# A change to a kernel

A Trainium2 kernel in Tile. Each change is traced through the code before it is run; then its result is given, and at the end why.

## The inputs

From the reference program:

~~~python
D_MODEL = 1024
BATCH = 1
SEQ = 256
DEPTH = 2
GRID_W = 64
CTX_LEN = 256
EPS = 1e-6
ROPE_THETA = 10000.0
ROT_DIM = 32
Q_BLOCK = 128
DA_HEADS = 6
DA_DIM = ROT_DIM
DA_VDIM = 2 * DA_DIM
DA_W = DA_HEADS * DA_VDIM
MLA_HEADS = 6
MLA_Q_RANK = 256
MLA_KV_RANK = 128
MLA_NOPE = 64
MLA_ROPE = ROT_DIM
MLA_VDIM = 64
MLA_W = MLA_HEADS * MLA_VDIM
HG_HEADS = 4
HG_KDIM = 128
HG_VDIM = 64
HG_CHUNK = 64
HG_KW = HG_HEADS * HG_KDIM
HG_VW = HG_HEADS * HG_VDIM
FORGET_FLOOR = 1e-30
D_MIX = DA_W + MLA_W + HG_VW
D_IN = 3 * DA_W + MLA_Q_RANK + MLA_KV_RANK + MLA_ROPE + 3 * HG_KW + 2 * HG_VW
D_FF = 4 * D_MODEL
N_MOD = 6
kernel_name = 'hybrid_parallel_group_dit_block'
_drawn_inputs = setup_inputs
def setup_inputs(seed: int = 0) -> dict:
    key = jax.random.key(seed)
    ks = jax.random.split(key, 24)
    f32 = jnp.float32
    def nrm(k, shape, scale):
        return jax.random.normal(k, shape, f32) * scale
    return {
        'x': nrm(ks[0], (BATCH, SEQ, D_MODEL), 1.0),
        'c': nrm(ks[1], (BATCH, D_MODEL), 1.0),
        'ctx': nrm(ks[2], (BATCH, CTX_LEN, D_MODEL), 1.0),
        'c_ctx': nrm(ks[3], (D_MODEL,), 1.0),
        'w_mod': nrm(ks[4], (DEPTH, D_MODEL, N_MOD * D_MODEL), 0.5 * D_MODEL ** -0.5),
        'b_mod': nrm(ks[5], (DEPTH, N_MOD * D_MODEL), 0.01),
        'g_mix': 1.0 + nrm(ks[6], (DEPTH, D_MODEL), 0.05),
        'g_mlp': 1.0 + nrm(ks[7], (DEPTH, D_MODEL), 0.05),
        'w_in': nrm(ks[8], (DEPTH, D_MODEL, D_IN), D_MODEL ** -0.5),
        'w_out': nrm(ks[9], (DEPTH, D_MIX, D_MODEL), D_MIX ** -0.5),
        'da_lambda': nrm(ks[10], (DEPTH, 4, DA_DIM), 0.1),
        'da_subln_g': 1.0 + nrm(ks[11], (DEPTH, DA_VDIM), 0.05),
        'mla_g_cq': 1.0 + nrm(ks[12], (DEPTH, MLA_Q_RANK), 0.05),
        'mla_g_ckv': 1.0 + nrm(ks[13], (DEPTH, MLA_KV_RANK), 0.05),
        'mla_w_uq': nrm(ks[14], (DEPTH, MLA_Q_RANK, MLA_HEADS * (MLA_NOPE + MLA_ROPE)), MLA_Q_RANK ** -0.5),
        'mla_w_ukv': nrm(ks[15], (DEPTH, MLA_KV_RANK, MLA_HEADS * (MLA_NOPE + MLA_VDIM)), MLA_KV_RANK ** -0.5),
        'hg_lower_bounds': 1.0 + nrm(ks[16], (2, DEPTH, HG_KW), 0.1),
        'hg_norm_g': 1.0 + nrm(ks[17], (DEPTH, HG_VDIM), 0.05),
        'w_ff1': nrm(ks[18], (DEPTH, D_MODEL, D_FF), D_MODEL ** -0.5),
        'w_ff2': nrm(ks[19], (DEPTH, D_FF, D_MODEL), D_FF ** -0.5),
        'g_final': 1.0 + nrm(ks[20], (D_MODEL,), 0.05),
    }
def setup_inputs(seed=0):
    import zlib
    import numpy as np
    out = dict(_drawn_inputs(seed))
    spreads = {}
    factors = {'g_mix': 3.174,
     'da_lambda': 5.566,
     'da_subln_g': 5.664,
     'mla_g_cq': 8.0,
     'mla_g_ckv': 8.0,
     'hg_lower_bounds': 8.0,
     'hg_norm_g': 8.0}
    for name, (base, spread) in spreads.items():
        noise = np.random.default_rng([zlib.crc32(name.encode()), seed]).standard_normal(out[name].shape)
        drawn = base * np.exp(spread * noise) if base else spread * noise
        out[name] = jnp.asarray(drawn.astype(out[name].dtype))
    for name, factor in factors.items():
        out[name] = (out[name] * factor).astype(out[name].dtype)
    return out
~~~

## The kernel

This version passes the check below. Parts that the changes do not touch are left out, as marked.

~~~python
import math
from contextlib import ExitStack
import numpy as np
import concourse.bass as bass
from concourse import mybir
from concourse._compat import with_exitstack
F32 = mybir.dt.float32
F32R = mybir.dt.float32r
I32 = mybir.dt.int32
U8 = mybir.dt.uint8
AF = mybir.ActivationFunctionType
ALU = mybir.AluOpType
AX = mybir.AxisListType
DM = 1024
NTOK = 512
KT = 8
DEPTH = 2
EPS = 1e-6
MAGIC = float(0x5F3759DF)
C_DAQ, C_DAK, C_DAV, C_CQ, C_CKV, C_KR, C_HQ, C_HZF, C_HZB, C_HV = (
    0, 384, 768, 1152, 1408, 1536, 1568, 2080, 2592, 3104)
def mix(t, m, base, nblk, two):
    p = t.ap[0]
    return bass.AP(t.tensor, t.offset + base, [[p[0], p[1]], [2 * m, nblk], [two, 2], [1, m]])
def mixT(t, m, base, nblk, two):
    p = t.ap[0]
    return bass.AP(t.tensor, t.offset + base, [[p[0], p[1]], [2 * m, nblk], [two, 2], [0, m]])
@with_exitstack
def net(ctx: ExitStack, tc, x, c, cx, c_ctx, w_mod, b_mod, g_mix, g_mlp, w_in, w_out, da_lambda, da_subln_g,
# ... lines 30 to 32 left out
    V, S, G, PE = nc.vector, nc.scalar, nc.gpsimd, nc.tensor
    const = ctx.enter_context(tc.tile_pool(name="const", bufs=1))
    wp = ctx.enter_context(tc.tile_pool(name="wp", bufs=1))
    ap_ = ctx.enter_context(tc.tile_pool(name="act", bufs=1))
    pp = ctx.enter_context(tc.tile_pool(name="pp", bufs=1, space=bass.MemoryType.PSUM))
    def psum(tag, shape=(128, 512)):
        return pp.tile(list(shape), F32, tag=tag, name=tag, bufs={"mm": 4, "sc": 2, "tp": 2}[tag])
    ident = const.tile([128, 128], F32, name="ident")
# ... lines 41 to 45 left out
    masks = const.tile([128, 5, 128], U8, name="masks")
# ... lines 47 to 59 left out
    ghg = const.tile([128, DEPTH, 64], F32, name="ghg")
    S.dma_start(out=csb[:, 0, :], in_=c[0].rearrange("(p k) -> p k", k=KT))
    S.dma_start(out=csb[:, 1, :], in_=c_ctx.rearrange("(p k) -> p k", k=KT))
    S.dma_start(out=ident, in_=k_ident)
    V.memset(scm, 0.0)
    V.memset(vec2, 0.0)
    S.dma_start(out=vec1[0:96, :], in_=b_mod.rearrange("l (i p) -> (l i) p", p=128))
    S.dma_start(out=vec1[96:112, :], in_=g_mix.rearrange("l (i p) -> (l i) p", p=128))
    S.dma_start(out=vec1[112:128, :], in_=g_mlp.rearrange("l (i p) -> (l i) p", p=128))
    S.dma_start(out=vec2[0:8, :], in_=g_final.rearrange("(i p) -> i p", p=128))
    S.dma_start(out=vec2[8:24, :], in_=hg_lb.rearrange("a l (i p) -> (a l i) p", p=128))
    S.dma_start(out=vec2[24:28, :], in_=g_cq.rearrange("l (i p) -> (l i) p", p=128))
    S.dma_start(out=vec2[28:30, :], in_=g_ckv)
# ... lines 73 to 76 left out
    S.activation(out=csg, in_=csb, func=AF.Sigmoid)
    V.tensor_mul(out=scm[:, :, 0:2].rearrange("p k r -> p r k"), in0=csg, in1=csb)
# ... lines 79 to 81 left out
        return wp.tile([128, 1024], F32, tag="raw", name="raw", bufs=4)
    def wunit(W, r0, nk, c0, ncol, extra=None):
        n = ncol + (extra[1] if extra else 0)
        raw = raw_tile()[:, 0:nk * n].rearrange("p (k f) -> p k f", k=nk)
# ... lines 86 to 90 left out
        wh = wp.tile([128, 1024], F32R, tag="wh", name="wh", bufs=3)[:, 0:nk * n].rearrange("p (k f) -> p k f", k=nk)
        wl = wp.tile([128, 1024], F32R, tag="wl", name="wl", bufs=3)[:, 0:nk * n].rearrange("p (k f) -> p k f", k=nk)
        S.copy(out=wh, in_=raw)
        V.tensor_sub(out=wl, in0=raw, in1=wh.bitcast(F32))
        return wh, wl
    def mm3(ps, lh, ll, rh, rl, start, stop):
        PE.matmul(ps, lh, rh, start=start, stop=False)
        PE.matmul(ps, lh, rl, start=False, stop=False)
        PE.matmul(ps, ll, rh, start=False, stop=stop)
    def lin_fm(W, r0, c0, ncol, nk, rhs, T, evac):
        per = min(nk, 1024 // ncol)
        nt = ncol // 128
        pss = [psum("mm") for _ in range(nt)]
        for k0 in range(0, nk, per):
            wh, wl = wunit(W, r0 + k0 * 128, per, c0, ncol)
            for i in range(nt):
                for k in range(per):
                    a, b = rhs(k0 + k)
                    cs = slice(128 * i, 128 * i + 128)
                    mm3(pss[i][:, 0:T], wh[:, k, cs], wl[:, k, cs], a, b, k0 + k == 0, k0 + k == nk - 1)
                if k0 + per == nk:
                    evac(i, pss[i][:, 0:T])
            yield
    def lin_tm(W, c0, ncol, extra, lhs, tiles, evac, nsel):
        n = ncol + (extra[1] if extra else 0)
        pss = {t: psum("mm") for t in tiles}
        for k0 in range(0, KT, 2):
            wh, wl = wunit(W, k0 * 128, 2, c0, ncol, extra)
            for t in tiles:
                w = nsel(t) if nsel else n
                for k in range(2):
                    a, b = lhs(k0 + k, t)
                    ps = pss[t][:, 0:w]
                    st, sp = k0 + k == 0, k0 + k == KT - 1
                    PE.matmul(ps, a, wh[:, k, 0:w], start=st, stop=False)
                    PE.matmul(ps, a, wl[:, k, 0:w], start=False, stop=False)
                    PE.matmul(ps, b, wh[:, k, 0:w], start=False, stop=sp)
                if k0 == KT - 2:
                    evac(t, pss[t])
            yield
    def rstd_small(ss, n, dim, tagp="rs"):
        mh = ap_.tile([128, 8], F32, tag="rs_m", name="rs_m", bufs=2)[:, 0:n]
        nh = ap_.tile([128, 8], F32, tag="rs_n", name="rs_n", bufs=2)[:, 0:n]
        y = ap_.tile([128, 8], F32, tag=tagp, name=tagp, bufs=4)[:, 0:n]
        t = ap_.tile([128, 8], F32, tag="rs_t", name="rs_t", bufs=2)[:, 0:n]
        V.tensor_scalar(out=mh, in0=ss, scalar1=1.0 / dim, scalar2=EPS, op0=ALU.mult, op1=ALU.add)
        V.tensor_scalar(out=y.bitcast(I32), in0=mh.bitcast(I32), scalar1=1, scalar2=None, op0=ALU.logical_shift_right)
        V.tensor_scalar(out=y.bitcast(I32), in0=y.bitcast(I32), scalar1=-1.0, scalar2=MAGIC, op0=ALU.mult, op1=ALU.add)
        V.tensor_scalar(out=nh, in0=mh, scalar1=-0.5, scalar2=None, op0=ALU.mult)
        for _ in range(3):
            V.tensor_mul(out=t, in0=y, in1=y)
            V.tensor_mul(out=t, in0=t, in1=nh)
            V.scalar_tensor_tensor(out=y, in0=t, scalar=1.5, in1=y, op0=ALU.add, op1=ALU.mult)
        return y
# ... lines 145 to 150 left out
        ps = psum("tp")
# ... lines 152 to 155 left out
    def sq_update(k, T0):
        T = NTOK - T0
# ... lines 158 to 165 left out
    def big_tile(nm):
        return wp.tile([128, KT, NTOK], F32R, tag="h", name=nm, bufs=2)
    def norm_mod(l, which, T0):
        T = NTOK - T0
        nt = T // 128
        ss = stats(acc_state["a"], nt)
# ... lines 172 to 190 left out
        ps = psum("mm")
# ... lines 192 to 202 left out
        V.tensor_copy(out=sb, in_=ps)
        tp = psum("tp")
# ... lines 205 to 219 left out
    def drain(g):
        for _ in g:
            pass
    g0 = mod_group(0, 0)
    for t in range(4):
# ... lines 225 to 227 left out
        for hf in range(2):
            tp = psum("sc")
# ... lines 230 to 238 left out
    tp = psum("tp")
    PE.transpose(tp[:, 0:128], vec1, ident)
    V.tensor_copy(out=vT1, in_=tp[:, 0:128])
    tp = psum("tp")
    PE.transpose(tp[:, 0:32], vec2, ident[0:32, 0:32])
    V.tensor_copy(out=vT2, in_=tp[:, 0:32])
    drain(g0)
    for tl, src in ((rot, k_rot), (cosT, k_cos), (sinT, k_sin), (krc, k_krc), (krs, k_krs)):
        S.dma_start(out=tl, in_=src)
    maskf = raw_tile()[:, 0:640].rearrange("p (m t) -> p m t", m=5)
    S.dma_start(out=maskf, in_=k_mask)
# ... lines 250 to 253 left out
    lv = lamv.rearrange("p l (a b) d -> p l a b d", b=2)
    V.tensor_mul(out=lp, in0=lv[:, :, :, 0, :], in1=lv[:, :, :, 1, :])
    V.tensor_reduce(out=ls, in_=lp, axis=AX.X, op=ALU.add)
    S.activation(out=ls, in_=ls, func=AF.Exp)
    V.tensor_sub(out=neglam, in0=ls[:, :, 1], in1=ls[:, :, 0])
    lam_init = [0.8 - 0.6 * math.exp(-0.3 * l) for l in range(DEPTH)]
    for l in range(DEPTH):
        V.tensor_scalar(out=neglam[:, l:l + 1], in0=neglam[:, l:l + 1], scalar1=-lam_init[l], scalar2=None, op0=ALU.add)
        V.tensor_scalar(out=gsub[:, l, :], in0=gsub[:, l, :], scalar1=1.0 - lam_init[l], scalar2=None, op0=ALU.mult)
    lbt = const.tile([128, 2, 2, 4], F32, name="lbt")
    lbm = const.tile([128, 2, 4], F32, name="lbm")
    lb1 = const.tile([128, 2, 4], F32, name="lb1")
    oml = const.tile([128, 2, 4], F32, name="oml")
    lbv = vT2[:, 8:24].rearrange("p (a l h) -> p a l h", a=2, l=2)
    V.tensor_max(out=lbm, in0=lbv[:, :, 0, :], in1=lbv[:, :, 1, :])
    for l in range(2):
        V.tensor_sub(out=lbt[:, :, l, :], in0=lbv[:, :, l, :], in1=lbm)
    S.activation(out=lbt, in_=lbt, func=AF.Exp)
    V.tensor_add(out=lbm, in0=lbt[:, :, 0, :], in1=lbt[:, :, 1, :])
    V.reciprocal(out=lbm, in_=lbm)
    for l in range(2):
        V.tensor_mul(out=lbt[:, :, l, :], in0=lbt[:, :, l, :], in1=lbm)
    V.tensor_add(out=lb1, in0=lbt[:, :, 0, :], in1=lbt[:, :, 1, :])
    V.tensor_sub(out=lb1, in0=lb1, in1=lbt[:, :, 0, :])
    V.tensor_scalar(out=oml, in0=lb1, scalar1=-1.0, scalar2=1.0, op0=ALU.mult, op1=ALU.add)
    sctx.close()
    def fill(n=1):
        while n > 0 and fillers:
            try:
                next(fillers[0])
                n -= 1
            except StopIteration:
                fillers.pop(0)
    def fill_end():
        if fillers and started:
            while started and fillers:
                fill(1)
    def fill_all():
        while fillers:
            fill(1)
    def layer(l):
        last = l == DEPTH - 1
        T0q = 256 if last else 0
        Tq = NTOK - T0q
# ... lines 298 to 312 stand in the diff
                return True
# ... lines 314 to 323 stand in the diff
            S.copy(out=dav[:, t, :], in_=ps[:, 0:384])
            if t < 2:
                V.tensor_copy(out=krt[:, t, :], in_=ps[:, 384:416])
            else:
                i = t - 2
                ks = dap.tile([128, 32], F32, tag="ks", name="ks", bufs=2)
# ... lines 330 to 337 left out
        def rope_evac(dst, ps, n):
            if n > 256:
                S.copy(out=dst[:, 0:n - 256], in_=ps[:, 0:n - 256])
            xr = dap.tile([128, 256], F32, tag="rx", name="rx", bufs=1)
            S.copy(out=xr, in_=ps[:, n - 256:n])
            rp = psum("tp")
            PE.matmul(rp[:, 0:256], rot, xr, start=True, stop=True)
            V.tensor_mul(out=dst[:, n - 256:n], in0=rp[:, 0:256], in1=sinT)
# ... lines 346 to 352 stand in the diff
                PE.transpose(tp[:, 128 * j:128 * j + 128], P[:, 128 * j:128 * j + 128], ident)
            PT = pool.tile([128, 512], F32, tag="PT", name="PT", bufs=2)
# ... lines 355 to 372 stand in the diff
                        j = 32 * (2 * h + cc)
                        ps = psum("mm")
                        PE.matmul(ps[:, 0:W], qT[j:j + 32, q0:q0 + 128], kT[j:j + 32, 0:W], start=True, stop=True)
                        V.tensor_reduce(out=mx[:, cc:cc + 1], in_=ps[:, 0:W], axis=AX.X, op=ALU.max)
# ... lines 377 to 383 stand in the diff
                    V.reciprocal(out=rc, in_=sm)
                    V.scalar_tensor_tensor(out=cf, in0=sm[:, 0:1], scalar=rc[:, 1:2], in1=neglam[:, l:l + 1],
# ... lines 386 to 392 stand in the diff
                        PE.matmul(op[:, 0:64], PT[:, 128 * j:128 * j + 128], dav[:, j, 64 * hd:64 * hd + 64],
# ... lines 394 to 601 stand in the diff
                k = k0 + i
                for r, a, b in streams:
                    V.scalar_tensor_tensor(out=xT[:, k, a:b], in0=ps[:, a - T0q:b - T0q],
                                           scalar=modT[l][:, r, gofs + k:gofs + k + 1], in1=xT[:, k, a:b],
                                           op0=ALU.mult, op1=ALU.add)
                if sq:
# ... lines 608 to 629 stand in the diff
            return a, b
        uqh, uql = split(None, [128, 2, 576], "uq")
        for i in range(2):
            raw = raw_tile()[:, 0:576]
            nc.sync.dma_start(out=raw, in_=w_uq[l, 128 * i:128 * i + 128, :])
            S.copy(out=uqh[:, i, :], in_=raw)
            V.tensor_sub(out=uql[:, i, :], in0=raw, in1=uqh[:, i, :].bitcast(F32))
        ukh, ukl = split(None, [128, 768], "uk")
        raw = raw_tile()[:, 0:768]
# ... lines 639 to 644 stand in the diff
        ss = stats(sq, 4)
        r = rstd_small(ss, 4, 128)
        bc = psum("sc")
        rows_to_bcast(bc, r, range(4))
        V.scalar_tensor_tensor(out=ckv, in0=bc, scalar=vT2[:, 28 + l:29 + l], in1=ckv, op0=ALU.mult, op1=ALU.mult)
        ckh, ckl = split(None, [128, 512], "ck")
        S.copy(out=ckh, in_=ckv)
        V.tensor_sub(out=ckl, in0=ckv, in1=ckh.bitcast(F32))
        S.activation(out=sq2[:, 0:Tq], in_=cq[:, 0, 0:Tq], func=AF.Square)
        sq3 = mp.tile([128, 512], F32, tag="msq", name="msq", bufs=2)
        S.activation(out=sq3[:, 0:Tq], in_=cq[:, 1, 0:Tq], func=AF.Square)
        V.tensor_add(out=sq3[:, 0:Tq], in0=sq3[:, 0:Tq], in1=sq2[:, 0:Tq])
        ss = stats(sq3, nq)
        r = rstd_small(ss, nq, 256)
        rq = mp.tile([128, 4], F32, name="rq")
        V.tensor_scalar(out=rq[:, 0:nq], in0=r, scalar1=96 ** -0.5, scalar2=None, op0=ALU.mult)
        cqh, cql = split(None, [128, 2, 512], "cq")
        for i in range(2):
            gcol = vT2[:, 24 + 2 * l + i:25 + 2 * l + i]
# ... lines 664 to 669 stand in the diff
        for t in range(4):
            ps = psum("mm")
            ts = slice(128 * t, 128 * t + 128)
            pv = ps[:, 0:384].rearrange("p (h e) -> p h e", h=6)
            PE.matmul(pv, ckh[:, ts], uvh, start=True, stop=False)
# ... lines 675 to 684 left out
        def mla_head(hd):
# ... lines 686 to 690 left out
            cs = slice(96 * hd, 96 * hd + 96)
# ... lines 692 to 703 left out
        def mla_pair(p):
            o = mp.tile([128, nq, 2, 64], F32, tag="om", name="om", bufs=2)
            for h in range(2):
                hd = 2 * p + h
                kb, qb = mla_head(hd)
                yield
                for qi, qt in enumerate(qtiles):
                    nk = 2 if qt < 2 else 4
                    W = 128 * nk
                    q0 = 128 * qt - T0q
                    mx = mp.tile([128, 3], F32, tag="mmx", name="mmx", bufs=4)
                    ps = psum("sc")
                    PE.matmul(ps[:, 0:W], qb[:, q0:q0 + 128], kb[:, 0:W], start=True, stop=True)
# ... lines 717 to 723 stand in the diff
                    V.reciprocal(out=rr, in_=mx[:, 2:3])
                    tp = psum("tp")
                    for j in range(nk):
                        PE.transpose(tp[:, 128 * j:128 * j + 128], pt[:, 128 * j:128 * j + 128], ident)
                    PT = mp.tile([128, 512], F32, tag="mPT", name="mPT", bufs=2)
                    V.tensor_copy(out=PT[:, 0:W], in_=tp[:, 0:W])
                    op = psum("tp")
                    for j in range(nk):
                        PE.matmul(op[:, 0:64], PT[:, 128 * j:128 * j + 128], mv[:, j, 64 * hd:64 * hd + 64],
                                  start=(j == 0), stop=(j == nk - 1))
                    S.activation(out=o[:, qi, h, :], in_=op[:, 0:64], func=AF.Copy, scale=rr)
# ... lines 735 to 753 stand in the diff
            for grp in range(2):
                hid = {}
                def ev_ff(j0):
                    def ev(i, ps):
                        a = fp.tile([128, 512], F32R, tag="fa", name="fa", bufs=16)
                        b = fp.tile([128, 512], F32R, tag="fb", name="fb", bufs=16)
                        t = ap_.tile([128, 512], F32, tag="ntmp", name="fr", bufs=2)
                        S.activation(out=t[:, 0:Tq], in_=ps, func=AF.Relu)
                        V.tensor_mul(out=t[:, 0:Tq], in0=t[:, 0:Tq], in1=t[:, 0:Tq])
                        S.copy(out=a[:, 0:Tq], in_=t[:, 0:Tq])
                        V.tensor_sub(out=b[:, 0:Tq], in0=t[:, 0:Tq], in1=a[:, 0:Tq].bitcast(F32))
                        hid[j0 + i] = (a, b)
                    return ev
                for cc in range(8):
                    drain(lin_fm(w_ff1[l], 0, 2048 * grp + 256 * cc, 256, KT, rhs_h, Tq, ev_ff(2 * cc)))
                rhs_f = lambda k: (hid[k][0][:, 0:Tq], hid[k][1][:, 0:Tq])
                for cc in range(4):
                    drain(lin_fm(w_ff2[l], 2048 * grp, 256 * cc, 256, 16, rhs_f, Tq, ev_res(40, 2 * cc, grp == 1)))
# ... lines 772 to 776 left out
    ss = stats(acc_state["a"], 2)
    r = rstd_small(ss, 2, DM)
    for k in range(KT):
        S.activation(out=xT[:, k, 256:], in_=xT[:, k, 256:], func=AF.Copy, scale=vT2[:, k:k + 1])
    for t in range(2):
        ob = raw_tile()
        for hf in range(2):
            tp = psum("sc")
# ... lines 785 to 789 left out
def constants():
# ... lines 791 to 808 left out
    masks = [((s // (2 * m) == t // (2 * m)) & (s // m != t // m)) for m in (1, 2, 4, 8)]
# ... lines 810 to 822 left out
def kernel(**inputs):
# ... lines 824 to 831 left out
    for name in _INS + list(consts):
        a = _np.ascontiguousarray(inputs[name] if name in inputs else consts[name])
        arrays[f"in_{name}_dram"] = a
        args.append(nc.dram_tensor(f"in_{name}_dram", a.shape, _mybir.dt.from_np(a.dtype), kind="ExternalInput").ap())
    for i, (shape, dtype) in enumerate(_OUTS):
        dt = _mybir.dt.from_np(_np.dtype(dtype))
        args.append(nc.dram_tensor(f"out_{i}_dram", shape, dt, kind="ExternalOutput").ap())
# ... lines 839 to 843 left out
~~~

## The check

Each version is built for the chip and then run in the instruction-level simulator with its race detector on. The run must end, and the outputs must be finite and agree with the reference within bounds. A version can fail by a data race, a semaphore race, a deadlock, NaN or inf, wrong values, a read of memory that it has not written, or a refusal by the build. The simulator fills memory that was never written with NaN and refuses most reads of bytes that still belong to an earlier tile. Tile gives a tile its slot at its first write; tiles of one tag take their slots in the order in which the code first writes them, while other ready work may be reordered; a deadlock over slots is found when the kernel is built. The race detector takes semaphore waits and drains, with what follows from them, as order. Queue order serves between TensorE's matmuls and transposes, except in the row-tile case below; on another engine it does not order a compute instruction's write after an earlier compute instruction's read, whatever the distance. It also counts as data races, when nothing orders them, two engines on one PSUM bank and 32-partition quadrant, reads included; two matmuls from different row tiles of one tiling mode into one bank and quadrant; and two Pool instructions in which different Q7 cores both read or both write the same 16 partitions, the cores being counted from each operand's start partition. A wait on an engine's compute instruction covers its earlier compute instructions. Most reads of SBUF or PSUM bytes last written under another tensor's name are refused, padding included.

## Change 1, to the kernel above

~~~diff
--- before.py
+++ after.py
@@ -298,15 +298,14 @@
         qtiles = [2, 3] if last else [0, 1, 2, 3]
         nq = len(qtiles)
         Wi = w_in[l]
-        lctx, hctx, dctx, tctx = ExitStack(), ExitStack(), ExitStack(), ExitStack()
+        lctx, hctx = ExitStack(), ExitStack()
         lp_ = lctx.enter_context(tc.tile_pool(name=f"ly{l}", bufs=1))
+        dap = lctx.enter_context(tc.tile_pool(name=f"da{l}", bufs=1))
         hp = hctx.enter_context(tc.tile_pool(name=f"hg{l}", bufs=1))
-        dap = dctx.enter_context(tc.tile_pool(name=f"da{l}", bufs=1))
         hh, hl = norm_mod(l, 0, 0)
         rhs_all = lambda k: (hh[:, k, :], hl[:, k, :])
         rhs_q = lambda k: (hh[:, k, T0q:], hl[:, k, T0q:])
         lhs_t = lambda k, t: (hh[:, k, 128 * t:128 * t + 128], hl[:, k, 128 * t:128 * t + 128])
-        bgq = []
         def step(g):
             try:
                 next(g)
@@ -314,10 +313,169 @@
             except StopIteration:
                 return False
         hg_live = [True]
-        def bg(n):
+        def pump(gs, n):
             for _ in range(n):
-                while bgq and not step(bgq[0]):
-                    bgq.pop(0)
+                while gs and not step(gs[0]):
+                    gs.pop(0)
+        Fg = [hp.tile([128, 2, 2, 2, 2, 128], F32, name=f"Fg{g}") for g in range(2)]
+        KE = [hp.tile([128, 2, 2, 2, 2, 128], F32, name=f"KE{g}") for g in range(2)]
+        hq = [hp.tile([128, 2, 2, 2, 128], F32, name=f"hq{g}") for g in range(2)]
+        hv = hp.tile([128, 4, 256], F32, name="hv")
+        gt = hp.tile([128, 4, 256], F32, name="gt")
+        obuf = lp_.tile([128, 4, 256], F32, name="obuf")
+        prs = [1] if last else [0, 1]
+        def ev_z(d, g):
+            def ev(i, ps):
+                h = 2 * g + i
+                pv = ps.rearrange("p (r c t) -> p r c t", r=2, c=2)
+                fo = Fg[g][:, :, d, :, i, :]
+                ko = KE[g][:, :, d, :, i, :]
+                S.activation(out=fo, in_=pv, func=AF.Sigmoid)
+                S.activation(out=ko, in_=pv, func=AF.Sigmoid, scale=-1.0)
+                if l:
+                    V.tensor_scalar(out=fo, in0=fo, scalar1=oml[:, d, h:h + 1], scalar2=lb1[:, d, h:h + 1],
+                                    op0=ALU.mult, op1=ALU.add)
+                    V.tensor_scalar(out=ko, in0=ko, scalar1=oml[:, d, h:h + 1], scalar2=None, op0=ALU.mult)
+                V.tensor_scalar(out=fo, in0=fo, scalar1=1e-30, scalar2=None, op0=ALU.max)
+            return ev
+        def ev_hq(g):
+            def ev(i, ps):
+                S.copy(out=hq[g][:, prs[0]:, :, i, :], in_=ps.rearrange("p (r c t) -> p r c t", c=2, t=128))
+            return ev
+        def ev_hv(t, ps):
+            S.copy(out=hv[:, t, :], in_=ps[:, 0:256])
+            if t in qtiles:
+                S.activation(out=gt[:, t, :], in_=ps[:, 256:512], func=AF.Sigmoid)
+                V.tensor_mul(out=gt[:, t, :], in0=gt[:, t, :], in1=ps[:, 256:512])
+        hgs = {}
+        D = 512
+        def hg_intra(g, pr):
+            withq = pr in prs
+            fc = Fg[g][:, pr].rearrange("p d c h t -> p d (c h) t")
+            kc = KE[g][:, pr].rearrange("p d c h t -> p d (c h) t")
+            hgs[g, pr] = st = {}
+            if withq:
+                qc = hq[g][:, pr].rearrange("p c h t -> p (c h) t")
+                st["QP"] = QP = hp.tile([128, 2, 4, 128], F32, tag="QP", name="QP", bufs=2)
+                st["AT"] = AT = hp.tile([128, 4, 128], F32, tag="AT", name="AT", bufs=2)
+                kd = hp.tile([128, 4, 128], F32, tag="Kt", name="kd", bufs=2)
+                V.tensor_add(out=kd, in0=kc[:, 0], in1=kc[:, 1])
+                V.tensor_mul(out=QP, in0=fc, in1=qc.unsqueeze(1).to_broadcast([128, 2, 4, 128]))
+                ps = psum("sc", (128, 4, 128))
+                for h in range(4):
+                    PE.matmul(ps[:, h, :], kd[:, h, :], qc[:, h, :], start=True, stop=True)
+                S.copy(out=AT, in_=ps)
+                psb = None
+                yield
+            for lv, m in enumerate((1, 2, 4, 8, 16, 32, 64)):
+                nb = 64 // m
+                if withq:
+                    if m <= 16:
+                        Kt = hp.tile([128, 4, 128], F32, tag="Kt", name="Kt", bufs=2)
+                        S.copy(out=Kt.rearrange("p h (b t m) -> p (h b) t m", t=2, m=m), in_=mix(kc, m, 0, 4 * nb, m + D))
+                    if m <= 8:
+                        ps = psum("sc", (128, 4, 128))
+                        for h in range(4):
+                            PE.matmul(ps[:, h, :], Kt[:, h, :], mix(QP[:], m, 128 * h + D, nb, m - D), start=True, stop=True)
+                        V.copy_predicated(out=AT, mask=masks[:, lv, :].unsqueeze(1).to_broadcast([128, 4, 128]), data=ps)
+                    else:
+                        if m == 16:
+                            psb = psum("sc", (128, 4, 128))
+                        for h in range(4):
+                            if m == 16:
+                                for j in range(0, 128, 32):
+                                    PE.matmul(psb[j:j + 32, h, j:j + 32], Kt[:, h, j:j + 32],
+                                              mix(QP[:], m, 128 * h + D + j, 1, m - D), start=True, stop=True,
+                                              tile_position=(0, j))
+                            else:
+                                for j in range(0, 128, 2 * m):
+                                    PE.matmul(psb[j:j + m, h, j + m:j + 2 * m], kc[:, 0, h, j:j + m],
+                                              QP[:, 0, h, j + m:j + 2 * m], start=True, stop=True, tile_position=(0, j))
+                                    PE.matmul(psb[j + m:j + 2 * m, h, j:j + m], kc[:, 1, h, j + m:j + 2 * m],
+                                              QP[:, 1, h, j:j + m], start=True, stop=True, tile_position=(0, j + m))
+                km = mix(kc, m, 0, 4 * nb, m + D)
+                V.tensor_mul(out=km, in0=km, in1=mixT(fc, m, m, 4 * nb, D - m))
+                if withq:
+                    qm = mix(QP[:], m, D, 4 * nb, m - D)
+                    V.tensor_mul(out=qm, in0=qm, in1=mixT(fc, m, D + m, 4 * nb, -D - m))
+                fa = fc.rearrange("p d h (b t m) -> p (d h b) t m", t=2, m=m)
+                V.tensor_mul(out=fa[:, :, 0, 0], in0=fa[:, :, 0, 0], in1=fa[:, :, 1, 0])
+                if m < 16 or not withq:
+                    yield
+            if withq:
+                V.copy_predicated(out=AT, mask=masks[:, 4, :].unsqueeze(1).to_broadcast([128, 4, 128]), data=psb)
+                yield
+        def hg_inter(g, pr, Sin):
+            Sf, Sb = Sin
+            up = psum("sc", (128, 2, 4, 64))
+            for d in range(2):
+                cs = [d] if pr == 1 else [0, 1]
+                tp = psum("tp", (128, 4, 128))
+                for c in cs:
+                    for h in range(2):
+                        PE.transpose(tp[:, 2 * c + h, :], KE[g][:, pr, d, c, h, :], ident)
+                kt = hp.tile([128, 4, 128], F32, tag="Kt", name="ktok", bufs=2)
+                sl = slice(2 * cs[0], 2 * cs[-1] + 2)
+                S.copy(out=kt[:, sl, :], in_=tp[:, sl, :])
+                for c in cs:
+                    for h in range(2):
+                        hd = 2 * g + h
+                        PE.matmul(up[:, d, 2 * c + h, :], kt[:, 2 * c + h, :], hv[:, 2 * pr + c, 64 * hd:64 * hd + 64],
+                                  start=True, stop=True)
+            def push(d, c, Sp):
+                Sn = hp.tile([128, 2, 64], F32, tag=f"S{d}", name=f"S{d}", bufs=4)
+                u = up[:, d, 2 * c:2 * c + 2, :]
+                if Sp is None:
+                    V.tensor_copy(out=Sn, in_=u)
+                else:
+                    V.tensor_mul(out=Sn, in0=Sp, in1=Fg[g][:, pr, d, c, :, 0:1].to_broadcast([128, 2, 64]))
+                    V.tensor_add(out=Sn, in0=u, in1=Sn)
+                return Sn
+            Sfm, Sbm = push(0, 0, Sf), push(1, 1, Sb)
+            Sout = (push(0, 1, Sfm), push(1, 0, Sbm)) if pr == 0 else None
+            yield
+            if pr in prs:
+                QP, AT = hgs[g, pr]["QP"], hgs[g, pr]["AT"]
+                op = psum("sc", (128, 2, 2, 64))
+                for c in range(2):
+                    for h in range(2):
+                        hd = 2 * g + h
+                        terms = [(AT[:, 2 * c + h, :], hv[:, 2 * pr + c, 64 * hd:64 * hd + 64])]
+                        a, b = (Sf, Sbm) if c == 0 else (Sfm, Sb)
+                        if a is not None:
+                            terms.append((QP[:, 0, 2 * c + h, :], a[:, h, :]))
+                        if b is not None:
+                            terms.append((QP[:, 1, 2 * c + h, :], b[:, h, :]))
+                        for i, (x1, x2) in enumerate(terms):
+                            PE.matmul(op[:, c, h, :], x1, x2, start=(i == 0), stop=(i == len(terms) - 1))
+                S.copy(out=obuf[:, 2 * pr:2 * pr + 2, 128 * g:128 * g + 128], in_=op.rearrange("p c h e -> p c (h e)"))
+                yield
+            return Sout
+        def hg_gate(pr):
+            o = obuf[:, 2 * pr:2 * pr + 2, :].rearrange("p c (h e) -> p (c h) e", h=4)
+            sq = hp.tile([128, 8, 64], F32, tag="Kt", name="osq", bufs=2)
+            ss = hp.tile([128, 8], F32, tag="oss", name="oss", bufs=2)
+            S.activation(out=sq, in_=o, func=AF.Square)
+            V.tensor_reduce(out=ss, in_=sq, axis=AX.X, op=ALU.add)
+            r = rstd_small(ss, 8, 64)
+            V.tensor_mul(out=o, in0=o, in1=r.unsqueeze(2).to_broadcast([128, 8, 64]))
+            V.tensor_mul(out=o, in0=o, in1=gt[:, 2 * pr:2 * pr + 2, :].rearrange("p c (h e) -> p (c h) e", h=4))
+            V.tensor_mul(out=o, in0=o, in1=ghg[:, l, :].unsqueeze(1).to_broadcast([128, 8, 64]))
+        def hg_gen():
+            S0 = {}
+            yield from hg_intra(0, 0)
+            yield from hg_intra(0, 1)
+            yield from hg_intra(1, 0)
+            for g in range(2):
+                S0[g] = yield from hg_inter(g, 0, (None, None))
+            if not last:
+                hg_gate(0)
+                yield
+            yield from hg_inter(0, 1, S0[0])
+            yield from hg_intra(1, 1)
+            yield from hg_inter(1, 1, S0[1])
+            hg_gate(1)
+            yield
         dav = dap.tile([128, 4, 384], F32, name="dav")
         krt = lp_.tile([128, 4, 32], F32, name="krt")
         def ev_dav(t, ps):
@@ -346,7 +504,7 @@
             V.tensor_mul(out=xr, in0=xr, in1=cosT)
             V.tensor_add(out=dst[:, n - 256:n], in0=dst[:, n - 256:n], in1=xr)
         dsc = 32 ** -0.5
-        oda = {}
+        DT = []
         def transpose_p(P, nk, pool):
             tp = psum("tp")
             for j in range(nk):
@@ -355,18 +513,17 @@
             S.copy(out=PT[:, 0:128 * nk], in_=tp[:, 0:128 * nk])
             return PT
         def da_pair(p, qT, kT):
-            o = hp.tile([128, nq, 2, 64], F32, tag="oda", name="oda", bufs=3)
-            oda[p] = o
+            o = DT[0].tile([128, nq, 2, 64], F32, tag="oda", name="oda", bufs=2)
             for qi, qt in enumerate(qtiles):
                 nk = 2 if qt < 2 else 4
                 W = 128 * nk
                 q0 = 128 * qt - T0q
                 for h in range(2):
-                    mx = dap.tile([128, 2], F32, tag="mx", name="mx", bufs=3)
-                    nb = dap.tile([128, 2], F32, tag="nb", name="nb", bufs=3)
-                    sm = dap.tile([128, 2], F32, tag="sm", name="sm", bufs=3)
-                    rc = dap.tile([128, 2], F32, tag="rc", name="rc", bufs=3)
-                    cf = dap.tile([128, 1], F32, tag="cf", name="cf", bufs=3)
+                    mx = DT[0].tile([128, 2], F32, tag="mx", name="mx", bufs=3)
+                    nb = DT[0].tile([128, 2], F32, tag="nb", name="nb", bufs=3)
+                    sm = DT[0].tile([128, 2], F32, tag="sm", name="sm", bufs=3)
+                    rc = DT[0].tile([128, 2], F32, tag="rc", name="rc", bufs=3)
+                    cf = DT[0].tile([128, 1], F32, tag="cf", name="cf", bufs=3)
                     P = []
                     pss = []
                     for cc in range(2):
@@ -377,7 +534,7 @@
                         pss.append(ps)
                     V.tensor_scalar(out=nb, in0=mx, scalar1=-dsc, scalar2=None, op0=ALU.mult)
                     for cc in range(2):
-                        pt = dap.tile([128, 512], F32, tag="P", name="P", bufs=3)
+                        pt = DT[0].tile([128, 512], F32, tag="P", name="P", bufs=3)
                         S.activation(out=pt[:, 0:W], in_=pss[cc][:, 0:W], func=AF.Exp, scale=dsc,
                                      bias=nb[:, cc:cc + 1], accum_out=sm[:, cc:cc + 1])
                         P.append(pt)
@@ -386,7 +543,7 @@
                                            op0=ALU.mult, op1=ALU.mult)
                     V.scalar_tensor_tensor(out=P[0][:, 0:W], in0=P[1][:, 0:W], scalar=cf, in1=P[0][:, 0:W],
                                            op0=ALU.mult, op1=ALU.add)
-                    PT = transpose_p(P[0], nk, dap)
+                    PT = transpose_p(P[0], nk, DT[0])
                     op = psum("tp")
                     hd = 2 * p + h
                     for j in range(nk):
@@ -394,208 +551,24 @@
                                   start=(j == 0), stop=(j == nk - 1))
                     S.activation(out=o[:, qi, h, :], in_=op[:, 0:64], func=AF.Copy, scale=rc[:, 0:1])
                     yield
-            sq = dap.tile([128, 512], F32, tag="P", name="osq", bufs=3)
+            sq = DT[0].tile([128, 512], F32, tag="P", name="osq", bufs=3)
             ov = o.rearrange("p q h e -> p (q h) e")
             n = 2 * nq
             S.activation(out=sq[:, 0:64 * n], in_=o.rearrange("p q h e -> p (q h e)"), func=AF.Square)
-            ss = dap.tile([128, 8], F32, tag="dss", name="dss", bufs=2)
+            ss = DT[0].tile([128, 8], F32, tag="dss", name="dss", bufs=2)
             V.tensor_reduce(out=ss[:, 0:n], in_=sq[:, 0:64 * n].rearrange("p (n e) -> p n e", e=64), axis=AX.X, op=ALU.add)
             r = rstd_small(ss[:, 0:n], n, 64)
             V.tensor_mul(out=ov, in0=ov, in1=r.unsqueeze(2).to_broadcast([128, n, 64]))
             V.tensor_mul(out=ov, in0=ov, in1=gsub[:, l, :].unsqueeze(1).to_broadcast([128, n, 64]))
+            emit_y(p, lambda i, qt: o[:, i].rearrange("p h e -> p (h e)"))
             yield
-        drain(lin_tm(Wi, C_DAV, 384, (C_KR, 32), lhs_t, [0, 1, 2, 3], ev_dav, None))
-        RD = 1 if last else 2
-        for p in range(3):
-            qT = dap.tile([128, 512], F32, tag="daq", name="daq", bufs=3)
-            kT = dap.tile([128, 512], F32, tag="dak", name="dak", bufs=3)
-            for _ in lin_fm(Wi, 0, C_DAQ + 128 * p, 128, KT, rhs_q, Tq, lambda i, ps: rope_evac(qT, ps, Tq)):
-                bg(RD)
-            for _ in lin_fm(Wi, 0, C_DAK + 128 * p, 128, KT, rhs_all, 512, lambda i, ps: rope_evac(kT, ps, 512)):
-                bg(RD)
-            bgq.append(da_pair(p, qT, kT))
-        Fg = hp.tile([128, 4, 2, 4, 128], F32, name="Fg")
-        KE = hp.tile([128, 4, 2, 4, 128], F32, name="KE")
-        hq = hp.tile([128, 4, 4, 128], F32, name="hq")
-        hv = hp.tile([128, 4, 256], F32, name="hv")
-        gt = hp.tile([128, 4, 256], F32, name="gt")
-        def ev_z(d, hb):
-            def ev(i, ps):
-                h = hb + i
-                fo = Fg[:, :, d, h, :]
-                ko = KE[:, :, d, h, :]
-                pv = ps.rearrange("p (c t) -> p c t", c=4)
-                S.activation(out=fo, in_=pv, func=AF.Sigmoid)
-                S.activation(out=ko, in_=pv, func=AF.Sigmoid, scale=-1.0)
-                if l:
-                    V.tensor_scalar(out=fo, in0=fo, scalar1=oml[:, d, h:h + 1], scalar2=lb1[:, d, h:h + 1],
-                                    op0=ALU.mult, op1=ALU.add)
-                    V.tensor_scalar(out=ko, in0=ko, scalar1=oml[:, d, h:h + 1], scalar2=None, op0=ALU.mult)
-                V.tensor_scalar(out=fo, in0=fo, scalar1=1e-30, scalar2=None, op0=ALU.max)
-            return ev
-        for d, c0 in ((0, C_HZF), (1, C_HZB)):
-            for hb in (0, 2):
-                for _ in lin_fm(Wi, 0, c0 + 128 * hb, 256, KT, rhs_all, 512, ev_z(d, hb)):
-                    bg(RD)
-                    fill()
-        def ev_hq(hb):
-            def ev(i, ps):
-                S.copy(out=hq[:, T0q // 128:, hb + i, :], in_=ps.rearrange("p (c t) -> p c t", c=nq))
-            return ev
-        for hb in (0, 2):
-            for _ in lin_fm(Wi, 0, C_HQ + 128 * hb, 256, KT, rhs_q, Tq, ev_hq(hb)):
-                bg(RD)
-                fill()
-        while bgq:
-            bg(1)
-        fill_end()
-        dctx.close()
-        def ev_hv(t, ps):
-            V.tensor_copy(out=hv[:, t, :], in_=ps[:, 0:256])
-            if t in qtiles:
-                S.activation(out=gt[:, t, :], in_=ps[:, 256:512], func=AF.Sigmoid)
-                V.tensor_mul(out=gt[:, t, :], in0=gt[:, t, :], in1=ps[:, 256:512])
-        cq = lp_.tile([128, 2, 512], F32, name="cq")
-        ckv = lp_.tile([128, 512], F32, name="ckv")
-        def ev_cq(i, ps):
-            S.copy(out=cq[:, i, 0:Tq], in_=ps)
-        def ev_ckv(i, ps):
-            S.copy(out=ckv, in_=ps)
-        ht = tctx.enter_context(tc.tile_pool(name=f"ht{l}", bufs=1))
-        QPs, ATs = {}, {}
-        def hg_stage1(ch):
-            withq = ch in qtiles
-            fc = Fg[:, ch]
-            kc = KE[:, ch]
-            D = 512
-            if withq:
-                QP = ht.tile([128, 2, 4, 128], F32, tag="QP", name="QP", bufs=2)
-                AT = ht.tile([128, 4, 128], F32, tag="AT", name="AT", bufs=2)
-                QPs[ch], ATs[ch] = QP, AT
-                kd = ht.tile([128, 4, 128], F32, tag="Kt", name="kd", bufs=2)
-                V.tensor_add(out=kd, in0=kc[:, 0], in1=kc[:, 1])
-                V.tensor_mul(out=QP, in0=fc, in1=hq[:, ch].unsqueeze(1).to_broadcast([128, 2, 4, 128]))
-                ps = psum("sc", (128, 4, 128))
-                for h in range(4):
-                    PE.matmul(ps[:, h, :], kd[:, h, :], hq[:, ch, h, :], start=True, stop=True)
-                S.copy(out=AT, in_=ps)
-                psb = None
-            yield
-            for lv, m in enumerate((1, 2, 4, 8, 16, 32, 64)):
-                nb = 64 // m
-                if withq:
-                    if m <= 16:
-                        Kt = ht.tile([128, 4, 128], F32, tag="Kt", name="Kt", bufs=2)
-                        S.copy(out=Kt.rearrange("p h (b t m) -> p (h b) t m", t=2, m=m), in_=mix(kc, m, 0, 4 * nb, m + D))
-                    if m <= 8:
-                        ps = psum("sc", (128, 4, 128))
-                        for h in range(4):
-                            PE.matmul(ps[:, h, :], Kt[:, h, :], mix(QP[:], m, 128 * h + D, nb, m - D), start=True, stop=True)
-                        V.copy_predicated(out=AT, mask=masks[:, lv, :].unsqueeze(1).to_broadcast([128, 4, 128]), data=ps)
-                    else:
-                        if m == 16:
-                            psb = psum("sc", (128, 4, 128))
-                        for h in range(4):
-                            if m == 16:
-                                for j in range(0, 128, 32):
-                                    PE.matmul(psb[j:j + 32, h, j:j + 32], Kt[:, h, j:j + 32],
-                                              mix(QP[:], m, 128 * h + D + j, 1, m - D), start=True, stop=True,
-                                              tile_position=(0, j))
-                            else:
-                                for j in range(0, 128, 2 * m):
-                                    PE.matmul(psb[j:j + m, h, j + m:j + 2 * m], kc[:, 0, h, j:j + m],
-                                              QP[:, 0, h, j + m:j + 2 * m], start=True, stop=True, tile_position=(0, j))
-                                    PE.matmul(psb[j + m:j + 2 * m, h, j:j + m], kc[:, 1, h, j + m:j + 2 * m],
-                                              QP[:, 1, h, j:j + m], start=True, stop=True, tile_position=(0, j + m))
-                km = mix(kc, m, 0, 4 * nb, m + D)
-                V.tensor_mul(out=km, in0=km, in1=mixT(fc, m, m, 4 * nb, D - m))
-                if withq:
-                    qm = mix(QP[:], m, D, 4 * nb, m - D)
-                    V.tensor_mul(out=qm, in0=qm, in1=mixT(fc, m, D + m, 4 * nb, -D - m))
-                fa = fc.rearrange("p d h (b t m) -> p (d h b) t m", t=2, m=m)
-                V.tensor_mul(out=fa[:, :, 0, 0], in0=fa[:, :, 0, 0], in1=fa[:, :, 1, 0])
-                if m < 16:
-                    yield
-            if withq:
-                V.copy_predicated(out=AT, mask=masks[:, 4, :].unsqueeze(1).to_broadcast([128, 4, 128]), data=psb)
-        def hg_state(ch, d, Sprev):
-            tp = psum("tp", (128, 4, 128))
-            for h in range(4):
-                PE.transpose(tp[:, h, :], KE[:, ch, d, h, :], ident)
-            kt = ht.tile([128, 4, 128], F32, tag="Kt", name="ktok", bufs=2)
-            S.copy(out=kt, in_=tp)
-            up = psum("sc", (128, 4, 64))
-            for h in range(4):
-                PE.matmul(up[:, h, :], kt[:, h, :], hv[:, ch, 64 * h:64 * h + 64], start=True, stop=True)
-            Sn = ht.tile([128, 4, 64], F32, tag=f"S{d}", name=f"S{d}", bufs=2)
-            if Sprev is None:
-                V.tensor_copy(out=Sn, in_=up)
-            else:
-                V.tensor_mul(out=Sn, in0=Sprev, in1=Fg[:, ch, d, :, 0:1].to_broadcast([128, 4, 64]))
-                V.tensor_add(out=Sn, in0=up, in1=Sn)
-            return Sn
-        def hg_out(ch, Sf, Sb):
-            QP, AT = QPs.pop(ch), ATs.pop(ch)
-            op = psum("sc", (128, 4, 64))
-            for h in range(4):
-                terms = [(AT[:, h, :], hv[:, ch, 64 * h:64 * h + 64])]
-                if Sf is not None:
-                    terms.append((QP[:, 0, h, :], Sf[:, h, :]))
-                if Sb is not None:
-                    terms.append((QP[:, 1, h, :], Sb[:, h, :]))
-                for i, (a, b) in enumerate(terms):
-                    PE.matmul(op[:, h, :], a, b, start=(i == 0), stop=(i == len(terms) - 1))
-            o = ht.tile([128, 4, 64], F32, tag="o", name="o", bufs=2)
-            sq = ht.tile([128, 4, 64], F32, tag="Kt", name="osq", bufs=2)
-            ss = ht.tile([128, 4], F32, tag="oss", name="oss", bufs=2)
-            S.copy(out=o, in_=op)
-            S.activation(out=sq, in_=op, func=AF.Square)
-            V.tensor_reduce(out=ss, in_=sq, axis=AX.X, op=ALU.add)
-            r = rstd_small(ss, 4, 64)
-            V.tensor_mul(out=o, in0=o, in1=r.unsqueeze(2).to_broadcast([128, 4, 64]))
-            V.tensor_mul(out=o, in0=o, in1=gt[:, ch, :].rearrange("p (h e) -> p h e", h=4))
-            V.tensor_mul(out=gt[:, ch, :].rearrange("p (h e) -> p h e", h=4), in0=o,
-                         in1=ghg[:, l, :].unsqueeze(1).to_broadcast([128, 4, 64]))
-        def hg_gen():
-            yield from hg_stage1(0)
-            yield from hg_stage1(1)
-            Sf1 = hg_state(0, 0, None)
-            Sb1 = hg_state(1, 1, None)
-            yield
-            if not last:
-                hg_out(0, None, Sb1)
-                yield
-                hg_out(1, Sf1, None)
-                yield
-            Sf2 = hg_state(1, 0, Sf1)
-            Sb0 = hg_state(0, 1, Sb1)
-            yield
-            yield from hg_stage1(2)
-            yield from hg_stage1(3)
-            Sb3 = hg_state(3, 1, Sb0)
-            yield
-            hg_out(2, Sf2, Sb3)
-            yield
-            Sf3 = hg_state(2, 0, Sf2)
-            yield
-            hg_out(3, Sf3, Sb0)
-            yield
-        bgq.append(hg_gen())
-        RH = 1 if last else 2
-        for _ in lin_tm(Wi, C_HV, 512, None, lhs_t, [0, 1, 2, 3], ev_hv, lambda t: 512 if t in qtiles else 256):
-            bg(RH)
-        for i in range(2):
-            for _ in lin_fm(Wi, 0, C_CQ + 128 * i, 128, KT, rhs_q, Tq, lambda _, ps, i=i: ev_cq(i, ps)):
-                bg(RH)
-        for _ in lin_fm(Wi, 0, C_CKV, 128, KT, rhs_all, 512, ev_ckv):
-            bg(RH)
-        yh, yl = big_tile("yh"), big_tile("yl")
+        ydst = {}
         def emit_y(k, src):
             tp = psum("tp")
             for i, qt in enumerate(qtiles):
                 PE.transpose(tp[:, 128 * i:128 * i + 128], src(i, qt), ident)
-            S.copy(out=yh[:, k, T0q:], in_=tp[:, 0:Tq])
-            V.tensor_sub(out=yl[:, k, T0q:], in0=tp[:, 0:Tq], in1=yh[:, k, T0q:].bitcast(F32))
+            S.copy(out=ydst['h'][:, k, T0q:], in_=tp[:, 0:Tq])
+            V.tensor_sub(out=ydst['l'][:, k, T0q:], in0=tp[:, 0:Tq], in1=ydst['h'][:, k, T0q:].bitcast(F32))
         streams = [(0, 256, 512)] if last else [(1, 0, 256), (0, 256, 512)]
         def ev_res(gofs, k0, sq):
             def ev(i, ps):
@@ -608,22 +581,52 @@
                     sq_update(k, T0q)
             return ev
         def proj_out(k0, nk, ncol, sq):
-            rhs_y = lambda k: (yh[:, k0 + k, T0q:], yl[:, k0 + k, T0q:])
+            rhs_y = lambda k: (ydst['h'][:, k0 + k, T0q:], ydst['l'][:, k0 + k, T0q:])
             for cc in range(DM // ncol):
                 yield from lin_fm(w_out[l], 128 * k0, ncol * cc, ncol, nk, rhs_y, Tq, ev_res(16, ncol // 128 * cc, sq))
+        hgq, daq = [], []
+        RH = 2 if last else 3
+        for g in range(2):
+            for d, c0 in ((0, C_HZF), (1, C_HZB)):
+                for _ in lin_fm(Wi, 0, c0 + 256 * g, 256, KT, rhs_all, 512, ev_z(d, g)):
+                    pump(hgq, RH)
+            for _ in lin_fm(Wi, 0, C_HQ + 256 * g, 256, KT, rhs_q, Tq, ev_hq(g)):
+                pump(hgq, RH)
+            if g == 0:
+                hgq.append(hg_gen())
+                for _ in lin_tm(Wi, C_HV, 512, None, lhs_t, [0, 1, 2, 3], ev_hv, lambda t: 512 if t in qtiles else 256):
+                    pump(hgq, RH)
+        for _ in lin_tm(Wi, C_DAV, 384, (C_KR, 32), lhs_t, [0, 1, 2, 3], ev_dav, None):
+            pump(hgq, RH)
         for p in range(3):
-            emit_y(p, lambda i, qt: oda[p][:, i].rearrange("p h e -> p (h e)"))
-        for _ in proj_out(0, 3, 256, False):
-            bg(RH + 1)
-        while bgq:
-            bg(2)
+            qT = dap.tile([128, 512], F32, tag="daq", name="daq", bufs=3)
+            kT = dap.tile([128, 512], F32, tag="dak", name="dak", bufs=3)
+            for _ in lin_fm(Wi, 0, C_DAQ + 128 * p, 128, KT, rhs_q, Tq, lambda i, ps: rope_evac(qT, ps, Tq)):
+                pump(hgq, RH)
+            for _ in lin_fm(Wi, 0, C_DAK + 128 * p, 128, KT, rhs_all, 512, lambda i, ps: rope_evac(kT, ps, 512)):
+                pump(hgq, RH)
+            daq.append(da_pair(p, qT, kT))
+        cq = lp_.tile([128, 2, 512], F32, name="cq")
+        ckv = lp_.tile([128, 512], F32, name="ckv")
+        def ev_cq(i, ps):
+            S.copy(out=cq[:, i, 0:Tq], in_=ps)
+        def ev_ckv(i, ps):
+            S.copy(out=ckv, in_=ps)
+        for i in range(2):
+            for _ in lin_fm(Wi, 0, C_CQ + 128 * i, 128, KT, rhs_q, Tq, lambda _, ps, i=i: ev_cq(i, ps)):
+                pump(hgq, RH)
+        for _ in lin_fm(Wi, 0, C_CKV, 128, KT, rhs_all, 512, ev_ckv):
+            pump(hgq, RH)
+        while hgq:
+            pump(hgq, 2)
             fill()
+        hctx.close()
+        ydst['h'], ydst['l'] = big_tile("yh"), big_tile("yl")
         for k in range(2):
-            emit_y(6 + k, lambda i, qt: gt[:, qt, 128 * k:128 * k + 128])
-        tctx.close()
-        hctx.close()
+            emit_y(6 + k, lambda i, qt: obuf[:, qt, 128 * k:128 * k + 128])
         mctx = ExitStack()
         mp = mctx.enter_context(tc.tile_pool(name=f"mla{l}", bufs=1))
+        DT.append(mctx.enter_context(tc.tile_pool(name=f"dt{l}", bufs=1)))
         def split(src, shape, nm):
             a = mp.tile(shape, F32R, name=nm + "h")
             b = mp.tile(shape, F32R, name=nm + "l")
@@ -639,6 +642,7 @@
         nc.sync.dma_start(out=raw, in_=w_ukv[l])
         S.copy(out=ukh, in_=raw)
         V.tensor_sub(out=ukl, in0=raw, in1=ukh.bitcast(F32))
+        pump(daq, 2)
         sq = mp.tile([128, 512], F32, tag="msq", name="msq", bufs=2)
         sq2 = mp.tile([128, 512], F32, tag="msq", name="msq", bufs=2)
         S.activation(out=sq, in_=ckv, func=AF.Square)
@@ -664,6 +668,7 @@
             V.tensor_scalar(out=cq[:, i, 0:Tq], in0=cq[:, i, 0:Tq], scalar1=gcol, scalar2=None, op0=ALU.mult)
             S.copy(out=cqh[:, i, 0:Tq], in_=cq[:, i, 0:Tq])
             V.tensor_sub(out=cql[:, i, 0:Tq], in0=cq[:, i, 0:Tq], in1=cqh[:, i, 0:Tq].bitcast(F32))
+        pump(daq, 2)
         mv = mp.tile([128, 4, 384], F32, name="mv")
         uvh = ukh.rearrange("p (h e) -> p h e", h=6)[:, :, 64:128]
         uvl = ukl.rearrange("p (h e) -> p h e", h=6)[:, :, 64:128]
@@ -717,7 +722,7 @@
                     V.tensor_reduce(out=mx[:, 0:1], in_=ps[:, 0:W], axis=AX.X, op=ALU.max)
                     V.tensor_scalar(out=mx[:, 1:2], in0=mx[:, 0:1], scalar1=rq[:, qi:qi + 1], scalar2=-1.0,
                                     op0=ALU.mult, op1=ALU.mult)
-                    pt = mp.tile([128, 512], F32, tag="mP", name="mP", bufs=3)
+                    pt = mp.tile([128, 512], F32, tag="mP", name="mP", bufs=2)
                     S.activation(out=pt[:, 0:W], in_=ps[:, 0:W], func=AF.Exp, scale=rq[:, qi:qi + 1],
                                  bias=mx[:, 1:2], accum_out=mx[:, 2:3])
                     rr = mp.tile([128, 1], F32, tag="mrr", name="mrr", bufs=4)
@@ -735,19 +740,23 @@
                     yield
             emit_y(3 + p, lambda i, qt: o[:, i].rearrange("p h e -> p (h e)"))
             yield
-        po = proj_out(6, 2, 512, False)
+        po = [proj_out(6, 2, 256, False)]
         n = 0
+        done = 0
         for p in range(3):
             for _ in mla_pair(p):
                 n += 1
-                if n % (4 if last else 9) == 0:
-                    step(po)
+                pump(daq, 1)
+                if n % 6 == 0:
+                    pump(po, 1)
                 fill()
-        drain(po)
+        while daq:
+            pump(daq, 1)
+        pump(po, 99)
         fill_end()
         mctx.close()
         lctx.close()
-        drain(proj_out(3, 3, 256, True))
+        drain(proj_out(0, 6, 128, True))
         with tc.tile_pool(name=f"mlp{l}", bufs=1) as fp:
             hh2, hl2 = norm_mod(l, 1, T0q)
             rhs_h = lambda k: (hh2[:, k, T0q:], hl2[:, k, T0q:])
~~~

### Trace

1. The diff, in order.
- Pool set-up: `dctx` and `tctx` go; `dap` moves into `lctx`, opened before `hp`. `bg` becomes `pump(gs, n)`.
- New HG code: `Fg`, `KE`, `hq` split into two tiles each (per head group g), layout (r, d, c, h, t). `hv`, `gt` and tags `QP`, `AT`, `Kt`, `S0`, `S1`, `oss` in `hp`; `obuf` in `lp_`. PSUM tags `sc` (2) and `tp` (2). `hg_intra`, `hg_inter`, `hg_gate`, and a new `hg_gen` order.
- DA scratch moves to `DT[0]`; `oda` gets bufs=2; `da_pair` now calls `emit_y`.
- `emit_y` and `proj_out` read `ydst`.
- The old HG code is removed. Projections are reordered, with `pump(hgq, RH)` between units.
- `hctx.close()` precedes `yh`/`yl`; `mP` drops to 2; DA is pumped among the MLA work; the final projection is `proj_out(0, 6, 128, True)`.

2. Pool nesting. The order is `lp_`, `dap`, `hp`; `hctx.close()` pops `hp`, then `mp` and `dt` open under `mctx`. `mctx.close()` and `lctx.close()` unwind in reverse, so the stack discipline holds. `DT[0]` is only indexed once `da_pair` is stepped, and the first `pump(daq, 2)` stands after `DT.append(...)`.

3. Index geometry. `Fg[g]` is [128, 2, 2, 2, 2, 128], with free strides r 1024, d 512, c 256, h 128. For `fc = Fg[g][:, pr].rearrange("p d c h t -> p d (c h) t")`, c and h merge at stride 128, giving [128, 2, 4, 128] with d at 512, which equals `D = 512`. In `mix(kc, m, 0, 4 * nb, m + D)` at m=1, the 256 blocks of step 2 cover 512 elements, and at m=64 the 4 blocks of 128 cover 512. Both match. `ev_z` writes [128, 2, 2, 128] from a 512-column bank; `ev_hq` in the last layer has Tq=256, so r=1 against `hq[g][:, 1:]`. Shapes agree.

4. State recurrence. With pr=0, `Sfm = push(0, 0, None)` and `Sbm = push(1, 1, None)`; out c=0 takes (None, Sbm) and c=1 takes (Sfm, None), as the removed `hg_out(0, None, Sb1)` and `hg_out(1, Sf1, None)` did. With pr=1, (Sf, Sbm) and (Sfm, Sb) match the old calls for chunks 2 and 3. `cs = [d] if pr == 1` transposes only the columns that `push` later reads from `up`. The arithmetic is equivalent.

5. Slots of `QP` and `AT`, layer 0. `last` is False, so `prs = [0, 1]` and every `hg_intra` has `withq` true. The generator runs:
 `yield from hg_intra(0, 0)`, `yield from hg_intra(0, 1)`, `yield from hg_intra(1, 0)`, and only then `S0[g] = yield from hg_inter(g, 0, (None, None))`.
 - `hg_intra(0, 0)`: QP#1 and AT#1 take slot one.
 - `hg_intra(0, 1)`: QP#2 and AT#2 take slot two. Tags are declared `bufs=2`.
 - `hg_intra(1, 0)`: QP#3 is first written by `V.tensor_mul(out=QP, ...)`. It needs QP#1 or QP#2 released.
 Who reads QP#1 last? `QP, AT = hgs[g, pr]["QP"], ...` in `hg_inter(0, 0)`, through `terms.append((QP[:, 1, 2 * c + h, :], b[:, h, :]))`. QP#2 is read in `hg_inter(0, 1, S0[0])`, later still.

6. Can the reader of QP#1 be moved ahead of the write of QP#3, since ready work may be reordered? Its operand is `Sbm`, which needs `up`, which needs `kt`, a tile of tag `Kt` (bufs=2). Tiles of a tag are first written in code order, so `ktok` follows all `Kt` tiles of `hg_intra(1, 0)`: kd, then m=1, 2, 4, 8, 16. Taking these by hand: kd is free of QP and is released by its `qc` matmuls; Kt(m=1) is read by `PE.matmul(ps[:, h, :], Kt[:, h, :], mix(QP[:], ...))`, which needs QP#3. Kt(m=2) may take kd's slot, but Kt(m=4) needs the slot of Kt(m=1), and that is held until QP#3 exists. `ktok` is therefore behind QP#3.
 The same holds through PSUM: `up` and `op` are `sc` tiles that follow the `sc` tiles of `hg_intra(1, 0)`, whose level products read QP#3. Likewise AT#3, written by `S.copy(out=AT, in_=ps)`, needs AT#1, read only by that `op` matmul.
 The cycle is QP#3 → release of QP#1 → `op` in `hg_inter(0, 0)` → `Sbm` → `ktok` → Kt(m=4) → Kt(m=1) release → QP#3. Nothing printed breaks it. The order does not depend on the pump rate, because it is inside one generator.

7. Does `hg_intra(1, 0)` also start too early in trace order? With q a call yields once after `AT`, four times for m=1 to 8, and once at the end: 6. Two calls make 12. The `C_HV` loop yields 4 times with RH=3, which is 12 steps. The next pump is after the first unit of `lin_fm(Wi, 0, c0 + 256 * g, ...)` for g=1: 256 columns give per=4 and two units, with `evac` only in the second. Step 13 thus traces `V.tensor_add(out=kd, in0=kc[:, 0], in1=kc[:, 1])` on `KE[1]` before `ev_z(0, 1)` has been called. `hq[1]` and `Fg[1]` are unwritten too. This is a second fault: a read with no earlier writer. Its effect would appear as unwritten memory in the simulator; whether the builder refuses such a read is not shown.

8. Remaining places, briefly. `yh`/`yl` take the `h` slots of `hh`/`hl`, whose last readers are the `C_CKV` units, earlier in the code. `proj_out(6, 2, 256, False)` reads k 6 and 7, written by the `emit_y(6 + k, ...)` calls; `proj_out(0, 6, 128, True)` reads 0 to 5, after `while daq` and all the MLA pairs. `obuf[:, 2:4]` is written before its reads in the last layer. `oda` with bufs=2 is released by the same generator's `emit_y`. `emit_y` keeps one `tp` tile per call with its readers directly behind. The widths of the `psb` matmuls are unchanged from the removed code.

9. Weighing. Two faults are found, both in layer 0. The slot cycle of step 6 holds on every schedule, since three QP tiles must be live with two slots, and it is found when the kernel is built. The early read of step 7 would otherwise be seen only in the simulator, unless the builder objects to it. The forecast is therefore that the build stops on a deadlock over the `QP`/`AT` slots, with a read of unwritten memory as the second possibility.

Verdict before the run: it deadlocks (chance of passing: 3 in 100).

### Result

The version deadlocked.

~~~text
DeadlockException: Deadlock detected!
Tile QP_996 (needed by I-1000, InstTensorTensor from kernel.py::363) is waiting for a slot of tag 'QP' (without tag= or offset=, a tile's tag is its name) of pool 'hg0' (bufs=2); all of that tag's slots are held by QP_646, QP_814.
Tile AT_997 (needed by I-1006, InstTensorCopy from kernel.py::367) is waiting for a slot of tag 'AT' (without tag= or offset=, a tile's tag is its name) of pool 'hg0' (bufs=2); all of that tag's slots are held by AT_647, AT_815.
Tile mm_1339 (needed by I-1347, InstMatmult from kernel.py::97) is waiting for a slot of tag 'mm' (without tag= or offset=, a tile's tag is its name) of pool 'pp' (bufs=4); all of that tag's slots are held by mm_1140, mm_1141, mm_964, mm_965.
Tile wh_1598 (needed by I-1600, InstTensorCopy from kernel.py::93) is waiting for a slot of tag 'wh' (without tag= or offset=, a tile's tag is its name) of pool 'wp' (bufs=3); all of that tag's slots are held by wh_1343, wh_1409, wh_1479.
Tile raw_1774 (needed by I-1775, InstDMACopy from kernel.py::86) is waiting for a slot of tag 'raw' (without tag= or offset=, a tile's tag is its name) of pool 'wp' (bufs=4); all of that tag's slots are held by raw_1595, raw_1650, raw_1681, raw_1735.
If the tiles on a line above must be live at the same time, raise bufs= for their tag or give some of them another tag.
  line 848, in kernel: with _tile.TileContext(nc) as tc:
~~~

## Trying a fix

Steps 5 and 6 found it: QP_996 and AT_997 belong to `hg_intra(1, 0)`; QP_646, QP_814, AT_645's successor AT_647 and AT_815 hold both slots. The mm, wh and raw lines queue behind it. One generator per group, appended after that group's projections, also cures step 7.

~~~diff
--- before.py
+++ after.py
@@ -462,19 +462,15 @@
             V.tensor_mul(out=o, in0=o, in1=gt[:, 2 * pr:2 * pr + 2, :].rearrange("p c (h e) -> p (c h) e", h=4))
             V.tensor_mul(out=o, in0=o, in1=ghg[:, l, :].unsqueeze(1).to_broadcast([128, 8, 64]))
-        def hg_gen():
-            S0 = {}
-            yield from hg_intra(0, 0)
-            yield from hg_intra(0, 1)
-            yield from hg_intra(1, 0)
-            for g in range(2):
-                S0[g] = yield from hg_inter(g, 0, (None, None))
-            if not last:
+        def hg_gen(g):
+            yield from hg_intra(g, 0)
+            yield from hg_intra(g, 1)
+            S0 = yield from hg_inter(g, 0, (None, None))
+            if g == 1 and not last:
                 hg_gate(0)
                 yield
-            yield from hg_inter(0, 1, S0[0])
-            yield from hg_intra(1, 1)
-            yield from hg_inter(1, 1, S0[1])
-            hg_gate(1)
-            yield
+            yield from hg_inter(g, 1, S0)
+            if g == 1:
+                hg_gate(1)
+                yield
         dav = dap.tile([128, 4, 384], F32, name="dav")
         krt = lp_.tile([128, 4, 32], F32, name="krt")
@@ -593,6 +589,6 @@
             for _ in lin_fm(Wi, 0, C_HQ + 256 * g, 256, KT, rhs_q, Tq, ev_hq(g)):
                 pump(hgq, RH)
+            hgq.append(hg_gen(g))
             if g == 0:
-                hgq.append(hg_gen())
                 for _ in lin_tm(Wi, C_HV, 512, None, lhs_t, [0, 1, 2, 3], ev_hv, lambda t: 512 if t in qtiles else 256):
                     pump(hgq, RH)
~~~

At most two QP and two AT tiles are live, and group 1 is traced only after its gates, keys and queries are written. Three S0 and three S1 tiles per group fit four slots. The first `hg_inter` is traced in step 13, after `ev_hv` in both layers. Left open are the space of the longer-lived `dap`, and the removed early `fill_end()`, since `po` may read modulation columns that fillers likely write later. Chance of passing: 70 in 100.

The patched version read memory that it had not written, or went out of bounds.

~~~text
RuntimeError: Attempt to read data for sbuf tensor modT0_107 (id: 25) accessed memory that's uninitialized
~~~

### A second try, on top of the first

The build now completes and the slot cycle is gone; a fault that it hid shows. (The first text's AT_645 is in no message; AT_647 and AT_815 held the slots.) `modT0_107` is layer 0's modulation, and fillers likely write its later columns. The original traced twelve `fill()` calls in the gate and query loops, then `fill_end()`, before any `proj_out`. The change dropped both. In layer 0 the generators end inside the pumped projections: 16 and 18 steps, the latter against 12 in the `C_DAV` loop and 18 after it. So `while hgq` makes no `fill()`, and `pump(po, 1)` at n=6 traces `ev_res(16, ...)` after five. Every gate must be written first. `fill_all()` before `hctx.close()` supplies that; `fill_end()` would do nothing if no filler has started.

~~~diff
--- before.py
+++ after.py
@@ -617,4 +617,5 @@
             pump(hgq, 2)
             fill()
+        fill_all()
         hctx.close()
         ydst['h'], ydst['l'] = big_tile("yh"), big_tile("yl")
~~~

All fillers are traced before the first `ev_res`, so both layers' gates should have writers. No projection holds `mm` tiles at that point and no `da_pair` has begun, so the drain should bring no slot cycle. Later `fill()` calls find an empty list. The build passed with the present pools, so space is settled. What remains is a further fault behind this read, such as a race or a wrong value among the DA and MLA steps. Chance of passing: 84 in 100.

The patched version passed the check.

The last run confirms that the modulation columns lacked a writer in time; the message never named `ev_res`, and what fillers write was guessed from left-out lines. The patched version was not run on a chip. The pair of patches cures both faults that the runs reported, though no run tested the `fill_all()` hunk on the kernel with other hunks absent. Given up are the early `hg_intra(1, 0)` and fillers spread over the MLA steps. `fill()` in the gate and query loops, then `fill_end()`, is another place.

"Every gate must be written first" is too wide: `ev_res(16, ...)` does not use the columns of `ev_res(40, ...)`. "18 after it" is 27. "In step 13 ... in both layers" fails in layer 1: step 14.

## Why change 1 failed

The deciding rule, that tiles of one tag are first written in code order, comes from the stated rules of the check. Before the change `hg_gen` called `hg_out(0, None, Sb1)` and `hg_out(1, Sf1, None)` ahead of `hg_stage1(2)`, so in layer 0 both pairs had their readers before a third was wanted.

The fault that the second run reported falls under another stated rule: a version can fail by a read of memory that it has not written. Tile orders a read after the writes that stand before it in the code, so a filler traced after its reader gives that reader nothing to wait for. The twelve `fill()` calls per layer and the `fill_end()` that stood before the first `proj_out` protected these reads. The change removed them, and the five `fill()` calls left before the first `ev_res` did not make up for them.

On a chip. The build stops while the instructions are being ordered, so no program exists and nothing reaches a chip.

The trace in hindsight. Step 6 decided it, after the slot count of step 5. Step 1 slips in giving `hq` the layout (r, d, c, h, t), since `hq` has no d axis. Step 5 quotes the `QP[:, 1, ...]` term as the last read of QP#1; in code order the last is the `QP[:, 0, ...]` term of c=1, with `Sfm`, which waits for `up` just as well. Step 9 places both faults in layer 0, but the early read stands in layer 1 too: there step 14 traces `hg_intra(1, 0)` after the first unit of `ev_z(1, 1)`'s projection, before that evacuation has written the d=1 half of `KE[1]` and `Fg[1]`.

The early read of step 7 is real in the code. No run tested it, since the build stopped on the slots, and the doubt whether the builder would refuse such a read stays unsettled. The patched version does not have it: `hgq.append(hg_gen(g))` stands after the projections of group g.

Step 8 compared the `y` tiles, `obuf` and the PSUM widths, but not the modulation that `ev_res` reads. The third fault, which the first run hid, was therefore missing from the two of step 9.

To carry over. When a generator is reordered so that several producer stages run before their consumers, count the tiles live at once per tag against `bufs`, and check whether the releasing consumer itself needs a later tile of a tag the blocked stage uses. Also count pumps against yields, to see whether a stage is traced before its inputs are written, and do the same for background fillers whenever a change removes a `fill()` or a `fill_end()`.
